# A change to a kernel

A Trainium2 kernel in raw Bass. Each change is traced through the code before it is run; then its result is given, and at the end why.

## The inputs

From the reference program:

~~~python
D_MODEL = 1024
BATCH = 1
SEQ = 256
DEPTH = 2
N_MEM = 256
HEAD_DIM = 64
EPS = 1e-6
MASK_VALUE = -1e9
LB_FLOOR = 1e-30
FOX_W = D_MODEL // 4
FOX_H = FOX_W // HEAD_DIM
FOX_BLOCK = 128
HG_W = D_MODEL // 4
HG_H = HG_W // HEAD_DIM
HG_K = HEAD_DIM
HG_V = HEAD_DIM
HG_CHUNK = 64
M2_W = D_MODEL // 2
M2_P = HEAD_DIM
M2_H = M2_W // M2_P
M2_G = 2
M2_N = 128
M2_CONV = 4
M2_CHUNK = 128
M2_CONV_CH = M2_W + 2 * M2_G * M2_N
D_MIX = FOX_W + HG_W + M2_W
IN_SPLITS = (FOX_W, FOX_W, FOX_W, FOX_H, HG_W, HG_W, HG_W, HG_W, M2_W, M2_CONV_CH, M2_H)
D_IN = 3 * FOX_W + FOX_H + 4 * HG_W + M2_W + M2_CONV_CH + M2_H
XA_H = 4
XA_D = D_MODEL // XA_H
D_FF = 128 * ((8 * D_MODEL // 3 + 127) // 128)
N_EXPERTS = 8
TOP_K = 2
MOE_BLOCK = 128
N_DENSE = (DEPTH + 1) // 2
N_MOE = DEPTH // 2
kernel_name = 'hybrid_fox_hgrn2_ssd_moe_trunk'
~~~

The reference program's inputs, by name, type and shape:

~~~text
x: float32 [1, 256, 1024]
mem: float32 [1, 256, 1024]
mix_norm_w: float32 [2, 1024]
w_in: float32 [2, 1024, 3340]
fox_f_bias: float32 [2, 4]
fox_norm_w: float32 [2, 256]
hg_lb_raw: float32 [2, 256]
hg_norm_w: float32 [2, 256]
m2_conv_w: float32 [2, 4, 1024]
m2_conv_b: float32 [2, 1024]
m2_dt_bias: float32 [2, 8]
m2_a_log: float32 [2, 8]
m2_d: float32 [2, 8]
m2_norm_w: float32 [2, 512]
w_out: float32 [2, 1024, 1024]
xa_norm_w: float32 [2, 1024]
xa_mem_norm_w: float32 [2, 1024]
xa_w_q: float32 [2, 1024, 1024]
xa_w_kv: float32 [2, 1024, 2048]
xa_w_o: float32 [2, 1024, 1024]
ffn_norm_w: float32 [2, 1024]
ffn_w1: float32 [1, 1024, 5632]
ffn_w2: float32 [1, 2816, 1024]
moe_router: float32 [1, 1024, 8]
moe_w1: float32 [1, 8, 1024, 5632]
moe_w2: float32 [1, 8, 2816, 1024]
final_norm_w: float32 [1024]
~~~

## The kernel

This version passes the check below. Parts that the changes do not touch are left out, as marked.

~~~python
from contextlib import ExitStack
import numpy as np
import concourse.bass as bass
from concourse import mybir
ALU = mybir.AluOpType
ACT = mybir.ActivationFunctionType
F32 = mybir.dt.float32
F32R = mybir.dt.float32r
U32 = mybir.dt.uint32
AX = mybir.AxisListType
P = 128
D = 1024
S = 256
NT = S // P
KT = D // P
DEPTH = 2
DFF = 2816
NF = DFF // P
NE = 8
DH = 64
FOX_H, HG_H, M2_H = 4, 4, 8
EPS = 1e-6
# ... lines 23 to 44 left out
LIGHT = P // 2
WHOLE = (4, 5, 6, 8, 9)
WHOLE2 = 3
def unit_chunks(u):
    return (2 * u, 2 * u + 1) if u < NF // 2 else (W1_CHUNKS + u - NF // 2,)
def turns():
# ... lines 51 to 64 stand in the diff
        ("z", "R"), ("xk0", "T"), ("xk1", "T"), ("xv0", "R"), ("out0", "R"), ("out1", "R"), ("xv1", "R"),
        ("xq0", "T"), ("xq1", "T"), ("xo0", "R"), ("xo1", "R"))
PIDX = {name: i for i, (name, _) in enumerate(PROJ)}
PAIRS = {"out0": "out1", "xo0": "xo1"}
CHUNKS = [(a, c) for name, _ in PROJ if name not in PAIRS.values()
# ... lines 70 to 77 left out
for _l in range(DEPTH):
    for _name, _w in _PER_LAYER:
        PCOL[_name, _l] = (_n, _n + _w)
        _n += _w
for _name, _w in (("lb_raw", 4), ("router", KT * NE), ("final_w", D)):
    PCOL[_name] = (_n, _n + _w)
    _n += _w
# ... lines 85 to 91 stand in the diff
NCONST = _n
def constants():
    r = np.arange(P)
    upto = (r[:, None] <= r[None, :]).astype(np.float32)
    one = np.ones((P, P), np.float32)
# ... lines 97 to 103 stand in the diff
    return np.concatenate([p.astype(np.float32) for p in parts], axis=1)
def level_masks():
    r = np.arange(P)
    masks = [r[:, None] == r[None, :]]
    for half in LEVELS:
        same = (r[:, None] // (2 * half)) == (r[None, :] // (2 * half))
        masks.append(same & ((r[:, None] // half) % 2 == 0) & ((r[None, :] // half) % 2 == 1))
    return np.stack(masks, axis=1).astype(np.uint32).reshape(P, -1)
def build(nc, x, mem, par, con, lvl, lin_w, ffn_w, out):
    groups = []
    for layer in range(DEPTH):
# ... lines 115 to 120 left out
    def evac_count(g):
        return sum(by_dve(q) == by_dve(g) for q in groups[:GI[g] + 1] if q[0] != "w1")
    def chunk0(layer, name=None):
# ... lines 124 to 131 left out
    with ExitStack() as ctx:
        def sb(name, shape, dt=F32):
            return ctx.enter_context(nc.sbuf_tensor(name, shape, dt))[:]
        def sem(name):
            return ctx.enter_context(nc.semaphore(name))
# ... lines 137 to 139 left out
        def over(name, at, n):
            return nc.alloc_sbuf_tensor_at(name, [P, n], F32R, offset=arena_at + 4 * at)[:]
# ... lines 142 to 149 left out
        xTh, xTl = sb("xTh", [P, KT, S], F32R), sb("xTl", [P, KT, S], F32R)
# ... lines 151 to 154 left out
        XG = P + LIGHT
# ... lines 156 to 179 left out
        def carve(at, *shape):
            n = int(np.prod(shape))
            assert at + n <= ARENA, at + n
            v = arena[:, at:at + n]
            if len(shape) == 1:
                return v
            names = "abcd"[:len(shape)]
            return v.rearrange(f"p ({' '.join(names)}) -> p {' '.join(names)}",
                               **{c: s for c, s in zip(names[1:], shape[1:])})
        def const(name):
            return consts[:, CCOL[name][0]:CCOL[name][1]]
        def par_(name, layer=None):
            a, b = PCOL[name if layer is None else (name, layer)]
            return params[:, a:b]
# ... lines 194 to 236 left out
        xnh, xnl = (over(name, at, NT * D).rearrange("p (t d) -> p t d", t=NT)
# ... lines 238 to 240 left out
        yHh, yHl = (over(name, at + (NF - D // P) * P, D) for name, at in (("yHh", 0), ("yHl", NF * P)))
# ... lines 242 to 244 left out
        lgated = carve(13056, 2, S)
        sel = over("sel", 13568, NT * 2 * P).rearrange("p (t s) -> p t s", t=NT)
# ... lines 247 to 255 stand in the diff
                          for name, at in (("lastLh", 0), ("lastLl", D)))
        squared = nc.alloc_sbuf_tensor_at("squared", [P, NT, D], F32, offset=mT_at + 4 * 2 * D)[:]
# ... lines 258 to 279 left out
        ssq = small_(20)
        rstd = small_(20)
        lg = small_(NT * NE).rearrange("p (t e) -> p t e", e=NE)
        top8 = small_(NT * 8).rearrange("p (t e) -> p t e", e=8)
        idx8 = small_(NT * 8).rearrange("p (t e) -> p t e", e=8)
        idxf = small_(NT * 8).rearrange("p (t e) -> p t e", e=8)
        gd = small_(NT)
# ... lines 287 to 305 left out
        pb = ctx.enter_context(nc.psum_tensor("pb", [P, 8, 512], F32))[:]
# ... lines 307 to 316 left out
        xn_ready = sem("xn_ready")
# ... lines 318 to 321 left out
        rows_ready = sem("rows_ready")
# ... lines 323 to 325 left out
        ss_ready = sem("ss_ready")
        rs_ready = sem("rs_ready")
        lin_act = sem("lin_act")
        lin_dve = sem("lin_dve")
# ... lines 330 to 383 left out
        g_ready = sem("g_ready")
        hT_hi = sem("hT_hi")
# ... lines 386 to 392 stand in the diff
        routed_ok = sem("routed_ok")
        x_loaded = [sem(f"x_loaded{i}") for i in range(XRING)]
# ... lines 395 to 419 left out
        last_hi = sem("last_hi")
        last_lo = sem("last_lo")
# ... lines 422 to 429 stand in the diff
        fin_ready = sem("fin_ready")
        fin_weighted = sem("fin_weighted")
# ... lines 432 to 457 left out
        def projected(eng, name, layer):
            eng.wait_ge(w_used, last_chunk(layer, name) + 1)
# ... lines 460 to 462 left out
        def rows_no(layer, what):
            i = ("mix", "mem", "heads", "m2", "xa", "ffn").index(what)
            return 6 * layer + i + (1 if layer and i else 0)
# ... lines 466 to 473 left out
        def _(sp):
            sp.dma_start(h[:, :, :], x.rearrange("b (t p) d -> p (b t) d", p=P)).then_inc(x_in, 16)
            early = CCOL["iota"][0]
            sp.dma_start(consts[:, 0:early], con[:, 0:early]).then_inc(first_in, 16)
            columns = PCOL["router"][0]
            sp.dma_start(params[:, 0:columns], par[:, 0:columns]).then_inc(first_in, 16)
            def load(n, src):
                if n >= RING:
                    sp.wait_ge(w_used, n - RING + 1)
                sp.dma_start(raw[:, n % RING, 0:width(n)], src[:, 0:width(n)]).then_inc(slot_loaded[n % RING], 16)
            for layer in range(DEPTH):
                for c in range(LIN_CHUNKS):
                    load(chunk0(layer, PROJ[0][0]) + c, lin_w[layer * LIN_CHUNKS + c])
                    if layer == 0 and c == RING + 3:
                        sp.dma_start(lmask[:, :, :].rearrange("p a b -> p (a b)"), lvl).then_inc(masks_in, 16)
                    if layer == 0 and c == RING - 1:
                        sp.dma_start(consts[:, early:], con[:, early:]).then_inc(tables_in, 16)
                        sp.dma_start(params[:, columns:], par[:, columns:]).then_inc(tables_in, 16)
# ... lines 492 to 494 left out
            sp.wait_ge(xa_o, 8)
            def load_experts(p):
                ids = {}
                for n, (kind, i, c) in enumerate(STREAM):
                    at = p * NSTREAM + n
                    if at >= XRING:
                        sp.wait_ge(w_used, MOE0 + at - XRING + 1)
# ... lines 502 to 508 stand in the diff
                        q = column(kind, i)
                        ids[kind, i] = sp.value_load(eid[0:1, q:q + 1].bitcast(U32), min_val=0, max_val=NE - 1)
                    e = ids.get((kind, i), 0)
                    slot = landed(p, n)[0]
                    sp.dma_start(xraw_slots[slot], ffn_w[1 + e, c]).then_inc(x_loaded[slot], 16)
            load_experts(0)
            sp.wait_ge(routed_ok, 1)
# ... lines 516 to 518 left out
            for t in range(NT):
                sp.wait_ge((fin_ready, fin_act)[t], 1)
                sp.dma_start(out.rearrange("b (t p) d -> p (b t) d", p=P)[:, t, :], xn[:, t, :]).then_inc(out_sent, 16)
            sp.wait_ge(out_sent, 16 * NT)
        @block.gpsimd
        def _(pool):
            pool.wait_ge(first_in, 32)
            roots = [0]
            def root(cols):
                pool.wait_ge(ss_ready, roots[0] + 1)
# ... lines 529 to 531 left out
                nc.gpsimd.tensor_tensor(rs, ss, const("minus_half")[:, 0:n].rearrange("p (t c) -> p t c", t=NT),
                                        ALU.pow).then_inc(rs_ready, 1)
            def root_rows():
                pool.wait_ge(ss_ready, roots[0] + 1)
                roots[0] += 1
                nc.gpsimd.tensor_tensor(rstd[:, 0:NT], ssq[:, 0:NT], const("minus_half")[:, 0:NT],
                                        ALU.pow).then_inc(rs_ready, 1)
# ... lines 539 to 564 left out
            def root_tile(t):
                pool.wait_ge(ss_ready, roots[0] + 1)
                roots[0] += 1
                nc.gpsimd.tensor_tensor(rstd[:, t:t + 1], ssq[:, t:t + 1], const("minus_half")[:, 0:1],
                                        ALU.pow).then_inc(rs_ready, 1)
# ... lines 570 to 586 left out
        def _(act):
# ... lines 588 to 599 left out
            def mean_square(src, by_dve=True):
                if by_dve:
                    squares[0] += 1
                    act.wait_ge(rows_ready, squares[0])
                squared_no[0] += 1
                nc.scalar.activation(sq[:, 1, :], src[:, 1, :], ACT.Square, scale=D ** -0.5,
                                     accum_out=ssq[:, 1:2]).then_inc(sq_act, 1)
            def square_tile(t, c=slice(0, D)):
                squares[0] += 1
                squared_no[0] += 1
                act.wait_ge(rows_ready, squares[0])
                nc.scalar.activation(xn[:, t, c], h[:, t, c], ACT.Square, scale=D ** -0.5,
                                     accum_out=ssq[:, t:t + 1]).then_inc(sq_act, 1)
            act.wait_ge(x_in, 16)
            mean_square(h, False)
            def scaled_unit(t, root):
                act.wait_ge(rs_ready, root)
                nc.scalar.activation(xn[:, t, 0:P], const("ident"), ACT.Copy, scale=rstd[:, t:t + 1]).then_inc(xn_act, 1)
# ... lines 618 to 634 left out
            def take(name, layer, *ops):
# ... lines 636 to 638 left out
                for dst, a, z, func, scale, one in ops:
                    src = pb[:, b:b + 2, a:z] if one is None else pb[:, b + one, a:z]
# ... lines 641 to 652 left out
            for layer in range(DEPTH):
# ... lines 654 to 672 left out
                    turn_out_tile(layer, "mix", mix_w, 1)
                split_to(gate0 + HRING)
                act.wait_ge(mem_in, 16 * (layer + 1))
# ... lines 676 to 683 stand in the diff
                act.wait_ge(xn_ready, rows_no(layer, "mem") + 1)
                for dst, odd, at in ((Qf, 0, 64), (Qf, 1, 0), (Kf, 0, 96), (Kf, 1, 32)):
                    rows = slice(at, at + 32)
                    unit = const("ident")[rows, at:at + 1].unsqueeze(2).to_broadcast([32, FOX_H // 2, S])
# ... lines 688 to 693 left out
                act.wait_ge(lin_act, evac_count(("hq_hf", layer)))
# ... lines 695 to 697 left out
                for one, dst, scale in ((0, Qf, DH ** -0.5), (1, Kf, 1.0)):
                    src = pb[:, bank("fq_fk", layer) + one, :].rearrange("p (a s) -> p a s", a=FOX_H // 2)
# ... lines 700 to 723 left out
                units = [const("units")[:, i:i + 1] for i in range(4)]
                sums = pb[:, 7, :].rearrange("p (r s) -> p r s", r=2)
                nc.scalar.activation(Qm, sums, ACT.Identity, scale=units[0], bias=units[1])
                nc.scalar.activation(Km, sums, ACT.Identity, scale=units[2], bias=units[3]).then_inc(m2_rows, 1)
# ... lines 728 to 735 left out
                def last_tap(i):
                    cw, cb = par_("conv_w", layer), par_("conv_b", layer)
                    act.wait_ge(lin_act, evac_count((f"xbc{i}", layer)))
# ... lines 739 to 831 left out
                split_to(last_chunk(layer, "xo1") + 1)
                if layer == DEPTH - 1:
                    nc.scalar.activation(rank_before, const("before"), ACT.Copy)
# ... lines 835 to 840 stand in the diff
                    turn_out_tile(layer, "ffn", par_("ffn_w", layer), t)
                after("xo1", layer)
                if layer == 0:
                    for j in range(NF // 2):
# ... lines 845 to 847 left out
                        nc.scalar.activation(silu[:, j % 2, :, :], pb[:, b:b + 2, 0:S], ACT.Silu).then_inc(silu_ready, 1)
                        act.wait_ge(g_ready, j + 1)
# ... lines 850 to 862 stand in the diff
            def experts(p):
                w = par_("ffn_w", 1)
                done = [HRING if p == 0 else HOMES]
                def splits_through(n):
                    while done[0] < NSPLIT and (done[0] < HOMES or SPLIT[done[0] - HOMES] <= n):
                        split_high(p, done[0])
                        done[0] += 1
                def first_hi_of(kind):
                    for r in (range(4) if kind == "H" else (4,)):
                        act.wait_ge(first_gathered, 5 * p + r + 1)
                        for k in (range(2 * r, 2 * r + 2) if kind == "H" else range(KT)):
                            if kind == "H":
                                src = pb[:, 4 + r, (k % 2) * P:(k % 2 + 1) * P]
# ... lines 876 to 882 left out
                def gathered_hi(i, phase):
                    for b in range(2):
                        act.wait_ge(gathered, (p * (PAIRS_E - 1) + i - 1) * 4 + 2 * phase + b + 1)
                        for x in range(2):
                            k = 4 * phase + 2 * b + x
                            src = pb[:, 3 * b, x * XG:(x + 1) * XG]
# ... lines 889 to 915 left out
                for a, (full, light) in enumerate(turns()):
# ... lines 917 to 924 left out
                    if full:
                        if u < NF // 2:
                            act.wait_ge(w_used, unit_end(p, "H", i, u))
# ... lines 928 to 930 left out
                        if u == UNITS - 1:
                            act.wait_ge(selT_ready, nth(p, i))
                            act.wait_ge(w_used, unit_end(p, "H", i, u))
# ... lines 934 to 959 left out
                nc.scalar.activation(lastLh[:, 512:D], pb[:, 5, :], ACT.Copy, scale=gs[:, 1:2]).then_inc(last_hi, 1)
# ... lines 961 to 976 left out
            act.wait_ge(rs_ready, 8 * DEPTH)
            nc.scalar.activation(xn[:, 1, :], xn[:, 1, :], ACT.Copy, scale=rstd[:, 1:2]).then_inc(fin_act, 1)
        @block.tensor
        def _(pe):
            ident = const("ident")
            upto, after, before, ones = const("upto"), const("after"), const("before"), const("ones")
# ... lines 983 to 987 left out
            def turn(no, rows, parts=range(4)):
                pe.wait_ge(xn_ready, rows + 1)
# ... lines 990 to 996 left out
            def turn_tile(layer, what, t):
                for b in range(4):
                    if what == "mix" and t and b >= 2:
                        pe.wait_ge(xT_lo, turn_no(layer, what) + b - 1)
                    for i in range(2):
                        k = 2 * b + i
# ... lines 1003 to 1008 stand in the diff
                nc.tensor.matmul(o, lh, rl, start=False, stop=False)
                return nc.tensor.matmul(o, ll, rh, start=False, stop=last)
            def parts(n):
                return whi[:, n % HRING, 0:width(n)], wlo[:, n % RING, 0:width(n)]
            def columns_ready(layer, what, k, t=0):
                count = 2 * (k // 2) + 2 if what == "ffn" else 4 * t + k // 2 + 1
                pe.wait_ge(xT_lo, turn_no(layer, what) + count)
# ... lines 1016 to 1029 left out
            def project(name, layer, act_in, chunks=(0, 1), norm=None):
                g = GI[name, layer]
                prev = groups[g - 2]
                if 0 in chunks and g >= 2 and prev[0] != "w1":
                    pe.wait_ge(lin_dve if by_dve(prev) else lin_act, evac_count(prev))
# ... lines 1035 to 1059 left out
            for layer in range(DEPTH):
# ... lines 1061 to 1063 left out
                else:
                    pe.wait_ge(xn_ready, rows_no(layer, "mix") + 1)
# ... lines 1066 to 1068 left out
                    pe.wait_ge(xn_ready, rows_no(layer, "mix") + 2)
# ... lines 1070 to 1086 left out
                pe.wait_ge(lin_act, evac_count(("fq_fk", layer)))
# ... lines 1088 to 1093 left out
                    nc.tensor.matmul(b[:, 0:P], ident, const("neg"), start=False, stop=True)
                    nc.tensor.matmul(b[:, P:3 * P], Qf[:, hd, P:S], Kf[:, hd, :], start=True, stop=False)
                    mm = nc.tensor.matmul(b[:, 2 * P:3 * P], ident, const("neg"), start=False, stop=True)
# ... lines 1097 to 1108 left out
                    nc.tensor.matmul(o[:, 0:P], Wm[:, 0, rnd, :], const("after"), start=True, stop=True)
# ... lines 1110 to 1209 left out
                def attend(hd):
                    if hd % 2:
                        pe.wait_ge(lin_act, evac_count((f"xq{hd // 2}", layer)))
# ... lines 1213 to 1249 left out
                project("xo0", layer, X, (0,))
                project("xo1", layer, X, (0,))
                pe.wait_ge(xa_ol, 2 * layer + 2)
# ... lines 1253 to 1259 stand in the diff
                turn_tile(layer, "ffn", 1)
                if layer == 0:
# ... lines 1262 to 1298 left out
                    second_product(W2_CHUNKS - 2, 1)
                    second_product(W2_CHUNKS - 1, 1)
# ... lines 1301 to 1319 stand in the diff
            nc.tensor.matmul(pb[:, 2, NE:2 * NE], rank_ones, routed_r[:, 0, :], start=True, stop=False)
            nc.tensor.matmul(pb[:, 2, NE:2 * NE], rank_before, routed_r[:, 1, :], start=False,
# ... lines 1322 to 1324 left out
                             stop=True).then_inc(rt_rank, 1)
            def experts(p):
# ... lines 1327 to 1332 stand in the diff
                            o, s, at = pb[:, 3, k * LIGHT:(k + 1) * LIGHT], slice(P, XG), KT
                        for t in range(NT):
                            for i, part in enumerate((xnh, xnl)):
# ... lines 1336 to 1391 left out
                def first_product(kind, i, j):
# ... lines 1393 to 1403 left out
                    for c in range(2):
                        if j == 0:
                            if i == 0:
                                pe.wait_ge(first_lo, 5 * p + (2 * c + 2 if kind == "H" else 5))
# ... lines 1408 to 1410 left out
                        for kk in range(KT // 2):
                            k = c * (KT // 2) + kk
                            first, last = k == 0, k == KT - 1
# ... lines 1414 to 1423 left out
                def second_product(kind, i, c, halves=range(2)):
# ... lines 1425 to 1437 left out
                    for k in range(2):
                        f = 2 * c + k
                        first, last = f == 0, f == NF - 1
# ... lines 1441 to 1464 left out
                def turn_light(i, j):
# ... lines 1466 to 1468 left out
                    for f in range(2):
                        mm = nc.tensor.transpose(pb[:, 7, f * LIGHT:(f + 1) * LIGHT],
                                                 lgated[0:LIGHT, j % 2, f * P:(f + 1) * P], ident[0:LIGHT, 0:LIGHT])
                    mm.then_inc(lhid_turned, 1)
                def last_bank(half, t):
# ... lines 1474 to 1480 stand in the diff
                        i, u = full
                        if u < NF // 2:
                            first_product("H", i, u)
                        else:
                            second_product("H", i, u - NF // 2).then_inc(w_used, 1)
# ... lines 1486 to 1537 left out
        def _(dve):
            chain, split = [0], [0]
            V = nc.vector
            def link(ins):
                chain[0] += 1
                ins.then_inc(dve_c, 1)
                dve.wait_ge(dve_c, chain[0])
            def split_to(n):
                while split[0] <= min(n, MOE0 - 1):
# ... lines 1547 to 1549 left out
                    V.tensor_tensor(wlo[:, m % RING, c], raw[:, m % RING, c], whi[:, m % HRING, c].bitcast(F32),
                                    ALU.subtract).then_inc(lo_ready, 1)
# ... lines 1552 to 1554 left out
            norms, squares = [0], [0]
            def root():
                norms[0] += 1
                dve.wait_ge(rs_ready, norms[0])
# ... lines 1559 to 1590 left out
            def square_tile1(c, at):
                link(V.scalar_tensor_tensor(out=xn[:, 1, c], in0=h[:, 1, c], scalar=1.0 / D, in1=h[:, 1, c],
                                            op0=ALU.mult, op1=ALU.mult, accum_out=ssq[:, at:at + 1]))
            def squares_of_tile():
                squares[0] += 1
                dve.wait_ge(sq_act, squares[0])
            def scaled_unit(t):
                root()
                V.tensor_scalar(xn[:, t, 0:P], const("ident"), rstd[:, t:t + 1], None, ALU.mult).then_inc(xn_ready, 1)
            def bc(ap, n):
                return ap.unsqueeze(2).to_broadcast([P, ap.shape[1], n])
            def split_low(p, i):
                n = SPLIT[i]
                slot = landed(p, n)[0]
                dve.wait_ge(hi_ready, split_no(p, n) + 1)
                V.tensor_tensor(xlo_slots[slot], xraw_slots[slot], high_home(p, n).bitcast(F32),
                                ALU.subtract).then_inc(lo_ready, 1)
            def add_rows(name, layer, half):
                projected(dve, name, layer)
                b = bank(name, layer)
                for t in (1, 0):
                    hh = h[:, t, half * 512:(half + 1) * 512]
                    V.tensor_tensor(hh, hh, pb[:, b + t, :], ALU.add).then_inc(lin_dve if t == 0 else (
# ... lines 1614 to 1625 left out
            ins.then_inc(xn_ready, 1)
            for layer in range(DEPTH):
# ... lines 1628 to 1645 left out
                else:
# ... lines 1647 to 1649 left out
                    V.tensor_scalar(ssq[:, 1:2], ssq[:, 1:2], EPS, None, ALU.add).then_inc(ss_ready, 1)
                    turn_out_tile(layer, "mix", mix_w, 0, range(2, 4))
                    scaled_unit(1)
                    turn_out_tile(layer, "mix", mix_w, 1)
                split_to(gate0 + HRING)
                dve.wait_ge(mem_in, 16 * (layer + 1))
# ... lines 1656 to 1664 stand in the diff
                    V.memset(Kl, 0.0)
                after("gate_small", layer)
                dve.wait_ge(lin_act, evac_count(("gate_small", layer)))
# ... lines 1668 to 1676 left out
                def convolve(half):
                    dve.wait_ge(lin_act, evac_count((f"xbc{half}", layer)))
# ... lines 1679 to 1838 left out
                V.tensor_tensor(xn[:, :, 256:512], xn[:, :, 256:512], gate, ALU.mult).then_inc(xn_ready, 1)
# ... lines 1840 to 1849 left out
                V.tensor_scalar(ss[:, :, 8:10], ss[:, :, 8:10], 1.0 / 256, EPS, ALU.mult, ALU.add).then_inc(ss_ready, 1)
# ... lines 1851 to 1855 left out
                ins.then_inc(xn_ready, 1)
# ... lines 1857 to 1863 left out
                dve.wait_ge(lin_dve, evac_count(("out1", layer)))
# ... lines 1865 to 1874 left out
                def softmax_scale(hd):
# ... lines 1876 to 1878 left out
                    V.tensor_tensor(Px[:, c, :], Px[:, c, :], bc(rinv[:, c], S), ALU.mult).then_inc(xa_pn, 1)
# ... lines 1880 to 1882 left out
                def outputs_lo(i):
                    dve.wait_ge(xa_oh, 2 * layer + i + 1)
                    V.tensor_tensor(xTl[:, 4 * i:4 * i + 4, :].rearrange("p (b a) s -> p b (a s)", a=2),
                                    pb[:, 4 + 2 * i:6 + 2 * i, :],
                                    xTh[:, 4 * i:4 * i + 4, :].rearrange("p (b a) s -> p b (a s)", a=2).bitcast(F32),
                                    ALU.subtract).then_inc(xa_ol, 1)
# ... lines 1889 to 1905 left out
                if layer == DEPTH - 1:
                    V.memset(keys, -1.0)
                    split_low(0, 0)
                def add_tile(t, half):
                    hh = h[:, t, half * 512:(half + 1) * 512]
                    return V.tensor_tensor(hh, hh, pb[:, bank(f"xo{half}", layer) + t, :], ALU.add)
# ... lines 1912 to 1917 stand in the diff
                square_tile1(slice(0, 512), 2)
                squares_of_tile()
                V.tensor_scalar(ssq[:, 0:1], ssq[:, 0:1], EPS, None, ALU.add).then_inc(ss_ready, 1)
                norms[0] += 1
                projected(dve, "xo1", layer)
                add_tile(1, 1).then_inc(lin_dve, 1)
                dve.wait_ge(lin_dve, evac_count(("xo1", layer)))
                square_tile1(slice(512, D), 3)
                V.scalar_tensor_tensor(out=ssq[:, 1:2], in0=ssq[:, 2:3], scalar=EPS, in1=ssq[:, 3:4], op0=ALU.add,
                                       op1=ALU.add).then_inc(ss_ready, 1)
                turn_out_tile(layer, "ffn", par_("ffn_w", layer), 0, range(1))
                scaled_unit(1)
                for b in range(4):
                    turn_out_tile(layer, "ffn", par_("ffn_w", layer), 1, (b,))
                    if b < 3:
                        turn_out_tile(layer, "ffn", par_("ffn_w", layer), 0, (b + 1,))
                after("xo1", layer)
                if layer == 0:
                    for j in range(NF // 2):
# ... lines 1937 to 1943 left out
                        V.tensor_tensor(hTl[:, 2 * j:2 * j + 2, :], gated[:, j % 2, :, :],
                                        hTh[:, 2 * j:2 * j + 2, :].bitcast(F32), ALU.subtract).then_inc(hT_lo, 1)
                    split_to(chunk0(0) + FFN_CHUNKS - 3 + HRING)
                    def add_tile(t):
                        hh = h[:, t, :].rearrange("p (n c) -> p n c", c=512)
                        return V.tensor_tensor(hh, hh, pb[:, 2 * t:2 * t + 2, :], ALU.add)
                    dve.wait_ge(tile0_done, 2)
                    add_tile(0).then_inc(rows_ready, 1)
                    squares_of_tile()
                    V.tensor_scalar(ssq[:, 0:1], ssq[:, 0:1], EPS, None, ALU.add).then_inc(ss_ready, 1)
# ... lines 1954 to 1981 stand in the diff
                for t in range(NT):
                    ins = V.tensor_scalar(sel[:, t, 0:P], const("iota"), scalars[t], None, ALU.is_equal)
# ... lines 1984 to 1995 left out
            def first_lo_of(p, kind):
                w = par_("ffn_w", 1)
                for r in (range(4) if kind == "H" else (4,)):
                    dve.wait_ge(first_hi, 5 * p + r + 1)
                    for k in (range(2 * r, 2 * r + 2) if kind == "H" else range(KT)):
                        if kind == "H":
                            low, src, s = xgHl, pb[:, 4 + r, (k % 2) * P:(k % 2 + 1) * P], slice(0, P)
                        else:
                            low, src, s = xgLl, pb[:, 3, k * LIGHT:(k + 1) * LIGHT], slice(P, XG)
                        ins = V.scalar_tensor_tensor(out=low[:, k, :], in0=src, scalar=w[:, k:k + 1],
# ... lines 2006 to 2017 stand in the diff
            link(V.max_index(eid.bitcast(U32), sorted_keys, keys))
            V.tensor_copy(eidf, eid.bitcast(U32)).then_inc(sorted_ok, 1)
            V.tensor_scalar(excess[:, 0:1], sorted_keys[:, 0:1], -(NE * P + NE - 0.5), None, ALU.add)
            V.tensor_scalar(excess[:, 1:2], sorted_keys[:, 3:4], -(NE * LIGHT + NE - 0.5), None, ALU.add)
# ... lines 2022 to 2027 stand in the diff
            def in_order(dst, src):
                for t in range(NT):
                    ins = V.tensor_tensor(picked[:, t, :, :], slot_of, src[:, t, :].unsqueeze(1).to_broadcast([P, NE, NE]),
# ... lines 2031 to 2048 left out
            def experts(p):
# ... lines 2050 to 2071 left out
                def hidden_lo(i, j):
# ... lines 2073 to 2075 left out
                    V.tensor_tensor(xhTl[:, 2 * j:2 * j + 2, :], pb[:, 6, 0:S].rearrange("p (f s) -> p f s", f=2),
                                    xhTh[:, 2 * j:2 * j + 2, :].bitcast(F32), ALU.subtract).then_inc(hT_lo, 1)
                def light_hidden_lo(i, j):
                    dve.wait_ge(lhT_hi, pair_no(p, i, j))
                    V.tensor_tensor(xhL[:, 2 * j:2 * j + 2, 1, :], pb[:, 7, 0:P].rearrange("p (f s) -> p f s", f=2),
                                    xhL[:, 2 * j:2 * j + 2, 0, :].bitcast(F32), ALU.subtract).then_inc(lhT_lo, 1)
# ... lines 2082 to 2088 left out
                for a, (full, light) in enumerate(turns()):
# ... lines 2090 to 2097 left out
                    if full:
# ... lines 2099 to 2104 left out
                        if u == UNITS - 1:
                            dve.wait_ge(yH_hi, nth(p, i))
                            V.scalar_tensor_tensor(out=yHl.rearrange("p (a c) -> p a c", a=2), in0=pb[:, 1:3, :],
                                                   scalar=gs[:, 0:1],
                                                   in1=yHh.rearrange("p (a c) -> p a c", a=2).bitcast(F32),
                                                   op0=ALU.mult, op1=ALU.subtract).then_inc(yH_lo, 1)
# ... lines 2111 to 2172 left out
def kernel(**inputs):
# ... lines 2174 to 2218 left out
    ffn = np.stack([swiglu(a["ffn_w1"][0], a["ffn_w2"][0], False)] +
# ... lines 2220 to 2233 left out
~~~

## The check

Each version is built for the chip and then run in the instruction-level simulator with its race detector on. The run must end, and the outputs must be finite and agree with the reference within bounds. A version can fail by a data race, a semaphore race, a deadlock, NaN or inf, wrong values, a read of memory that it has not written, or a refusal by the build. The simulator fills memory that was never written with NaN and refuses most reads of bytes that still belong to an earlier tile. The race detector takes semaphore waits and drains, with what follows from them, as order. Queue order serves between TensorE's matmuls and transposes, except in the row-tile case below; on another engine it does not order a compute instruction's write after an earlier compute instruction's read, whatever the distance. It also counts as data races, when nothing orders them, two engines on one PSUM bank and 32-partition quadrant, reads included; two matmuls from different row tiles of one tiling mode into one bank and quadrant; and two Pool instructions in which different Q7 cores both read or both write the same 16 partitions, the cores being counted from each operand's start partition. A wait on an engine's compute instruction covers its earlier compute instructions. Most reads of SBUF or PSUM bytes last written under another tensor's name are refused, padding included.

## Change 1, to the kernel above

~~~diff
--- before.py
+++ after.py
@@ -51,14 +51,14 @@
     total = PAIRS_E * UNITS
     return [((divmod(a, UNITS) if a < total else None), (divmod(a - LAG, UNITS) if a >= LAG else None))
             for a in range(total + LAG)]
-def whole(kind, c):
+def whole(kind, i, c):
     if c >= W1_CHUNKS:
         return kind == "H" and c < W1_CHUNKS + WHOLE2
-    return kind == "H" and c % 2 == 1 and c // 2 in WHOLE
+    return kind == "H" and c % 2 == 1 and (c // 2 in WHOLE or i == c // 2 == 0)
 STREAM = [(kind, at[0], c) for step in turns() for kind, at in zip("HL", step) if at
           for c in unit_chunks(at[1])]
 SIDX = {chunk: n for n, chunk in enumerate(STREAM)}
-SPLIT = [n for n, (kind, _, c) in enumerate(STREAM) if not whole(kind, c)]
+SPLIT = [n for n, chunk in enumerate(STREAM) if not whole(*chunk)]
 SPLIT_NO = {n: i for i, n in enumerate(SPLIT)}
 NSTREAM, NSPLIT = len(STREAM), len(SPLIT)
 PROJ = (("gate_small", "R"), ("hq_hf", "T"), ("fq_fk", "T"), ("fv_hi", "R"), ("xbc0", "T"), ("xbc1", "T"),
@@ -85,7 +85,7 @@
 NPAR = _n
 CCOL = {}
 _n = 0
-for _name, _w in (("ident", P), ("minus_half", 20), ("iota", P), ("pair", NE), ("units", 4), ("neg", P), ("upto", P),
+for _name, _w in (("ident", P), ("minus_half", 20), ("iota", P), ("units", 4), ("neg", P), ("upto", P),
                   ("ones", P), ("after", P), ("m2mask", 3 * P), ("before", P), ("restart", 2 * S)):
     CCOL[_name] = (_n, _n + _w)
     _n += _w
@@ -97,7 +97,6 @@
     row = [(np.arange(P)[:, None] % 32 == i) * 1.0 for i in range(4)]
     restart = np.broadcast_to((np.arange(2 * S) % 64 != 0).astype(np.float32), (P, 2 * S))
     parts = [np.eye(P, dtype=np.float32), np.full((P, 20), -0.5), np.broadcast_to(np.arange(P), (P, P)),
-             (r[:, None] % NE == np.arange(NE)[None, :]) & (r[:, None] < 2 * NE),
              np.concatenate([row[0] - row[2], row[1] + row[3], row[3] - row[1], row[0] + row[2]], axis=1),
              (upto - np.eye(P)) * NEG, upto, one, (r[:, None] > r[None, :]) * 1.0,
              upto, one, upto, upto - np.eye(P), restart]
@@ -247,9 +246,9 @@
         selT = over("selT", 14080, 2 * S).rearrange("p (e s) -> p e s", e=2)
         rank_before, rank_ones = over("rank_before", 14592, P), over("rank_ones", 14592 + P, P)
         routed_r = over("routed_r", 14592 + 2 * P, NT * NE).rearrange("p (t e) -> p t e", e=NE)
-        lgT = carve(14864, S)
+        hT = carve(0, NT, KT, P)
         RAW6 = 15392
-        router_parts = over("router_parts", 17440, KT * 2 * NE).rearrange("p (k a e) -> p k a e", a=2, e=NE)
+        router_w = carve(17440, KT, NE)
         yLh, yLl = (nc.alloc_sbuf_tensor_at(name, [P, D], F32R, offset=xT_at + 4 * (2 * NF * LIGHT + at))[:]
                     for name, at in (("yLh", -2 * D), ("yLl", -D)))
         lastLh, lastLl = (nc.alloc_sbuf_tensor_at(name, [P, D], F32R, offset=mT_at + 4 * at)[:]
@@ -386,7 +385,10 @@
         hT_lo = sem("hT_lo")
         xn_hi = sem("xn_hi")
         xn_lo = sem("xn_lo")
-        router_split = sem("router_split")
+        router_scaled = sem("router_scaled")
+        h_turned = sem("h_turned")
+        hT_act = sem("hT_act")
+        hT_dve = sem("hT_dve")
         rank_tables = sem("rank_tables")
         rt_sum = sem("rt_sum")
         rt_rank = sem("rt_rank")
@@ -422,8 +424,6 @@
         last_spread = sem("last_spread")
         last_added = sem("last_added")
         ffn_added = sem("ffn_added")
-        rt_cols = sem("rt_cols")
-        rt_copied = sem("rt_copied")
         rt_lg = sem("rt_lg")
         rt_d = sem("rt_d")
         rt_e = sem("rt_e")
@@ -502,7 +502,7 @@
                     elif 2 <= at < 2 + RING:
                         sp.wait_ge(w_used, MOE0 + at - 2 - RING + 1)
                     elif at == XRING - 1:
-                        sp.wait_ge(xn_lo, 2)
+                        sp.wait_ge(xn_lo, 3)
                     if (kind, i) != ("H", 0) and (kind, i) not in ids:
                         if len(ids) == 0:
                             sp.wait_ge(sorted_ok, 1)
@@ -676,8 +676,6 @@
                 mean_square(memrows, False)
                 if layer == 0:
                     act.wait_ge(tables_in, 32)
-                    nc.scalar.activation(router_parts[:, :, 0, :], par_("router").rearrange("p (k e) -> p k e", e=NE),
-                                         ACT.Copy).then_inc(router_split, 1)
                 take("gate_small", layer, (gate, 0, 256, ACT.Silu, 1.0, None),
                      (raw12, 256, 268, ACT.Copy, 1.0, None))
                 take("hq_hf", layer, (cols(hqT), 0, 512, ACT.Silu, 1.0, 0), (cols(hfT), 0, 512, ACT.Copy, 1.0, 1))
@@ -835,6 +833,8 @@
                     nc.scalar.activation(rank_ones, const("ones"), ACT.Copy).then_inc(rank_tables, 1)
                     split_high(0, 0)
                 square_tile(0)
+                if layer == DEPTH - 1:
+                    break
                 split_to(last_chunk(layer, "xo1") + 2)
                 scaled_unit(0, 8 * layer + 6)
                 for t in range(NT):
@@ -850,13 +850,21 @@
                         nc.scalar.activation(hTh[:, 2 * j:2 * j + 2, :], gated[:, j % 2, :, :],
                                              ACT.Copy).then_inc(hT_hi, 1)
                     split_to(chunk0(0) + FFN_CHUNKS - 3 + HRING)
-            for t in range(NT):
-                if t:
-                    act.wait_ge(xn_ready, rows_no(1, "ffn") + 1)
+            def rows_hi(t):
+                act.wait_ge(rs_ready, 8 * (DEPTH - 1) + 6 + t)
                 nc.scalar.activation(xnh[:, t, :], h[:, t, :], ACT.Copy, scale=rstd[:, t:t + 1]).then_inc(xn_hi, 1)
-            act.wait_ge(rt_cols, 1)
-            nc.scalar.activation(lgT[0:2 * NE, :], pb[0:2 * NE, 0, 0:S], ACT.Copy).then_inc(rt_copied, 1)
+            def columns_of(t, k, n):
+                src = pb[:, 4 + 2 * t + k // 4, 0:n * P].rearrange("p (k s) -> p k s", k=n)
+                nc.scalar.activation(hT[:, t, k:k + n, :], src, ACT.Copy).then_inc(hT_act, 1)
+            act.wait_ge(h_turned, 1)
+            columns_of(0, 0, 4)
+            rows_hi(0)
             split_high(0, 1)
+            act.wait_ge(h_turned, 3)
+            columns_of(1, 0, 4)
+            act.wait_ge(h_turned, 4)
+            columns_of(1, 4, 2)
+            rows_hi(1)
             split_high(0, 2)
             act.wait_ge(rt_d, 1)
             nc.scalar.activation(ge, gd, ACT.Exp).then_inc(rt_e, 1)
@@ -1003,6 +1011,11 @@
                         mm = nc.tensor.matmul(pb[:, tile_bank(what, t, b), i * P:(i + 1) * P],
                                               h[:, t, k * P:(k + 1) * P], xn[:, t, 0:P], start=True, stop=True)
                     mm.then_inc(turned, 1)
+            def turn_rows(t, half):
+                for i in range(4):
+                    k = 4 * half + i
+                    mm = nc.tensor.transpose(pb[:, 4 + 2 * t + half, i * P:(i + 1) * P], h[:, t, k * P:(k + 1) * P], ident)
+                mm.then_inc(h_turned, 1)
             def split_product(o, lhs, rhs, first, last):
                 (lh, ll), (rh, rl) = lhs, rhs
                 nc.tensor.matmul(o, lh, rh, start=first, stop=False)
@@ -1253,7 +1266,13 @@
                 rows_product("xo0", layer, X, 1, 0)
                 rows_product("xo1", layer, X, 1, 0).then_inc(tile0_done, 1)
                 rows_product("xo0", layer, X, 1, 1)
+                if layer == DEPTH - 1:
+                    pe.wait_ge(rows_ready, 3 * DEPTH)
+                    turn_rows(0, 0)
+                    turn_rows(0, 1)
                 rows_product("xo1", layer, X, 1, 1)
+                if layer == DEPTH - 1:
+                    break
                 pe.wait_ge(xn_act, layer + 1)
                 turn_tile(layer, "ffn", 0)
                 pe.wait_ge(xn_ready, rows_no(layer, "ffn") + 1)
@@ -1301,19 +1320,23 @@
             def keep_going(n):
                 for i in range(n):
                     nc.tensor.matmul(pb[:, 5, 0:P], ident, ident, start=True, stop=True)
-            pe.wait_ge(router_split, 2)
-            for k in range(KT):
-                columns_ready(1, "ffn", k, 1)
-                w = router_parts[:, k, :, :].rearrange("p a e -> p (a e)")
-                nc.tensor.matmul(pb[0:2 * NE, 0, 0:S], w, xTh[:, k, :], start=(k == 0), stop=False)
-                mm = nc.tensor.matmul(pb[0:2 * NE, 0, 0:S], w, xTl[:, k, :], start=False, stop=(k == KT - 1))
-            mm.then_inc(rt_cols, 1)
-            pe.wait_ge(rt_copied, 1)
+            pe.wait_ge(lin_dve, evac_count(("xo0", DEPTH - 1)))
+            turn_rows(1, 0)
+            pe.wait_ge(lin_dve, evac_count(("xo1", DEPTH - 1)))
+            turn_rows(1, 1)
+            pe.wait_ge(router_scaled, 1)
             for t in range(NT):
-                mm = nc.tensor.matmul(pb[:, 4, t * NE:(t + 1) * NE], lgT[0:2 * NE, t * P:(t + 1) * P],
-                                      const("pair")[0:2 * NE, :], start=True, stop=True)
-            mm.then_inc(rt_lg, 1)
-            keep_going(8)
+                for k in range(KT):
+                    if k == 0:
+                        pe.wait_ge(hT_act, t + 1)
+                    if t and k == 4:
+                        pe.wait_ge(hT_act, 3)
+                    if k == (6 if t else 4):
+                        pe.wait_ge(hT_dve, t + 1)
+                    mm = nc.tensor.matmul(pb[:, 4 + 2 * t, 0:NE], hT[:, t, k, :], router_w[:, k, :],
+                                          start=(k == 0), stop=(k == KT - 1))
+                mm.then_inc(rt_lg, 1)
+            keep_going(4)
             pe.wait_ge(rank_tables, 1)
             pe.wait_ge(rt_sum, 1)
             nc.tensor.matmul(pb[:, 2, 0:NE], rank_before, routed_r[:, 0, :], start=True, stop=True)
@@ -1327,6 +1350,8 @@
                 def gather_first(kind):
                     pe.wait_ge(sel_ready, 5 * p + (1 if kind == "H" else 2))
                     for k in range(KT):
+                        if kind == "H" and p == 0 and k % 4 == 0:
+                            pe.wait_ge(xn_lo, 2 + k // 4)
                         if kind == "H":
                             o, s, at = pb[:, 4 + k // 2, (k % 2) * P:(k % 2 + 1) * P], slice(0, P), 2
                         else:
@@ -1474,7 +1499,6 @@
                     return pb[:, (0, 3, 6, 7)[2 * half + t], :]
                 if p == 0:
                     keep_going(4)
-                    pe.wait_ge(xn_lo, 2)
                 gather_first("H")
                 for a, (full, light) in enumerate(turns()):
                     if full:
@@ -1656,9 +1680,8 @@
                 normalise(memrows)
                 if layer == 0:
                     dve.wait_ge(tables_in, 32)
-                    dve.wait_ge(router_split, 1)
-                    V.tensor_tensor(router_parts[:, :, 1, :], par_("router").rearrange("p (k e) -> p k e", e=NE),
-                                    router_parts[:, :, 0, :].bitcast(F32), ALU.subtract).then_inc(router_split, 1)
+                    V.tensor_tensor(router_w, par_("router").rearrange("p (k e) -> p k e", e=NE),
+                                    bc(par_("ffn_w", 1), NE), ALU.mult).then_inc(router_scaled, 1)
                 V.memset(xraw[:, :, 0:3], 0.0)
                 if layer == 0:
                     V.memset(Ql, 0.0)
@@ -1912,6 +1935,8 @@
                 dve.wait_ge(tile0_done, 2 * layer + 1)
                 add_tile(0, 0)
                 add_tile(0, 1).then_inc(rows_ready, 1)
+                if layer == DEPTH - 1:
+                    break
                 projected(dve, "xo0", layer)
                 add_tile(1, 0).then_inc(lin_dve, 1)
                 dve.wait_ge(lin_dve, evac_count(("xo0", layer)))
@@ -1954,28 +1979,45 @@
                     scaled_unit(0)
                     dve.wait_ge(w_used, chunk0(0) + FFN_CHUNKS)
                     add_tile(1).then_inc(rows_ready, 1)
-            def rows_lo(t):
+            def rows_lo(t, c=slice(0, D)):
                 dve.wait_ge(xn_hi, t + 1)
-                V.scalar_tensor_tensor(out=xnl[:, t, :], in0=h[:, t, :], scalar=rstd[:, t:t + 1],
-                                       in1=xnh[:, t, :].bitcast(F32), op0=ALU.mult, op1=ALU.subtract).then_inc(xn_lo, 1)
-            rows_lo(0)
-            dve.wait_ge(rt_lg, 1)
-            link(V.tensor_copy(lg, pb[:, 4, 0:NT * NE].rearrange("p (t e) -> p t e", e=NE)))
-            for t in range(NT):
+                V.scalar_tensor_tensor(out=xnl[:, t, c], in0=h[:, t, c], scalar=rstd[:, t:t + 1],
+                                       in1=xnh[:, t, c].bitcast(F32), op0=ALU.mult, op1=ALU.subtract).then_inc(xn_lo, 1)
+            iota8 = const("iota")[:, 0:NE]
+            def highest_two(t):
+                dve.wait_ge(rt_lg, t + 1)
+                link(V.tensor_copy(lg[:, t, :], pb[:, 4 + 2 * t, 0:NE]))
                 link(V.max(top8[:, t, :], lg[:, t, :]))
                 link(V.max_index(idx8[:, t, :].bitcast(U32), top8[:, t, :], lg[:, t, :]))
-                ins = V.tensor_copy(idxf[:, t, :], idx8[:, t, :].bitcast(U32))
-            link(ins)
-            iota8 = const("iota")[:, 0:NE]
-            for t in range(NT):
+                link(V.tensor_copy(idxf[:, t, :], idx8[:, t, :].bitcast(U32)))
                 V.tensor_scalar(oh[:, t, :], iota8, idxf[:, t, 0:1], None, ALU.is_equal)
-                ins = V.tensor_scalar(lg[:, t, :], iota8, idxf[:, t, 1:2], None, ALU.is_equal)
-            link(ins)
+                link(V.tensor_scalar(lg[:, t, :], iota8, idxf[:, t, 1:2], None, ALU.is_equal))
+            last = DEPTH - 1
+            squares_of_tile()
+            V.tensor_scalar(ssq[:, 0:1], ssq[:, 0:1], EPS, None, ALU.add).then_inc(ss_ready, 1)
+            projected(dve, "xo0", last)
+            add_tile(1, 0).then_inc(lin_dve, 1)
+            dve.wait_ge(lin_dve, evac_count(("xo0", last)))
+            square_tile1(slice(0, 512), 2)
+            dve.wait_ge(h_turned, 2)
+            V.tensor_copy(hT[:, 0, 4:KT, :], pb[:, 5, :].rearrange("p (k s) -> p k s", k=4)).then_inc(hT_dve, 1)
+            rows_lo(0)
+            projected(dve, "xo1", last)
+            add_tile(1, 1).then_inc(lin_dve, 1)
+            dve.wait_ge(lin_dve, evac_count(("xo1", last)))
+            square_tile1(slice(512, D), 3)
+            V.scalar_tensor_tensor(out=ssq[:, 1:2], in0=ssq[:, 2:3], scalar=EPS, in1=ssq[:, 3:4], op0=ALU.add,
+                                   op1=ALU.add).then_inc(ss_ready, 1)
+            norms[0] += 2
+            dve.wait_ge(h_turned, 4)
+            V.tensor_copy(hT[:, 1, 6:KT, :],
+                          pb[:, 7, 2 * P:4 * P].rearrange("p (k s) -> p k s", k=2)).then_inc(hT_dve, 1)
+            highest_two(0)
+            highest_two(1)
             V.tensor_tensor(routed_r, oh, lg, ALU.add).then_inc(rt_sum, 1)
+            rows_lo(1, slice(0, 512))
             link(V.tensor_tensor(routed, oh, lg, ALU.add))
             link(V.tensor_scalar(routed, routed, -4.0 * S, 4.0 * S, ALU.mult, ALU.add))
-            V.tensor_tensor(gd, top8[:, :, 1], top8[:, :, 0], ALU.subtract).then_inc(rt_d, 1)
-            rows_lo(1)
             dve.wait_ge(rt_rank, 1)
             link(V.tensor_tensor(pos, routed, pb[:, 2, 0:NT * NE].rearrange("p (t e) -> p t e", e=NE), ALU.add))
             def select_full(scalars):
@@ -2006,12 +2048,13 @@
                                                      in1=xgh[:, k, s].bitcast(F32), op0=ALU.mult, op1=ALU.subtract)
                     ins.then_inc(first_lo, 1)
             select_full([pos[:, t, 0:1] for t in range(NT)]).then_inc(sel_ready, 1)
+            rows_lo(1, slice(512, D))
+            link(V.tensor_tensor(gd, top8[:, :, 1], top8[:, :, 0], ALU.subtract))
+            V.tensor_tensor(gd, gd, rstd[:, 0:NT], ALU.mult).then_inc(rt_d, 1)
+            first_lo_of(0, "H")
             split_low(0, 1)
-            first_lo_of(0, "H")
-            split_low(0, 2)
             dve.wait_ge(rt_rank, 2)
             counts = pb[:, 3, 0:NE]
-            iota8 = const("iota")[:, 0:NE]
             link(V.scalar_tensor_tensor(out=keys[:, 1:NE], in0=counts[:, 1:NE], scalar=float(NE), in1=iota8[:, 1:NE],
                                         op0=ALU.mult, op1=ALU.add))
             link(V.max(sorted_keys, keys))
@@ -2022,6 +2065,7 @@
             link(V.tensor_scalar(excess[:, 2:3], counts[:, 0:1], -(P + 0.5), None, ALU.add))
             link(V.tensor_reduce(most, excess, AX.X, ALU.max))
             V.tensor_scalar(over_flag.bitcast(U32), most, 0.0, None, ALU.is_gt).then_inc(routed_ok, 1)
+            split_low(0, 2)
             dve.wait_ge(sorted_ok, 1)
             link(V.tensor_tensor(slot_of, iota8.unsqueeze(1).to_broadcast([P, NE, NE]),
                                  eidf.unsqueeze(2).to_broadcast([P, NE, NE]), ALU.is_equal))
~~~

### Trace

1. Hunks, in order:
- `whole` takes `i`; `SPLIT` loses (H,0,1).
- Constant "pair" goes from `CCOL` and from `parts`.
- `lgT` and `router_parts` go. `hT = carve(0, NT, KT, P)` is 2048 words at arena 0; `router_w = carve(17440, KT, NE)` is 64 words.
- Semaphores `router_scaled`, `h_turned`, `hT_act`, `hT_dve` come; `router_split`, `rt_cols`, `rt_copied` go.
- SP: the wait at `XRING - 1` becomes `xn_lo` 3.
- ACT: the router split goes; a break in layer 1; `rows_hi` and `columns_of` on PSUM banks 4, 6, 7.
- PE: `turn_rows` onto banks 4 to 7; a break; router matmuls in plain fp32 into banks 4 and 6; per-half `xn_lo` waits in `gather_first`.
- DVE: scaled router weights; a break; the layer-1 tail rewritten with copies from banks 5 and 7, `highest_two`, `rows_lo` in halves, `gd` scaled by `rstd`, and `split_low` moved.

2. Split list. `i == c // 2 == 0` with `c % 2 == 1` holds only for i=0, c=1. The stream opens (H,0,0), (H,0,1), (H,0,2), so `SPLIT` goes from 0,1,2 to 0,2,3. ACT's `split_high(0, 1)` now needs chunk 2, for which SP waits on `w_used` at MOE0 - RING + 1 instead of having a slot outside the ring. Can that close a cycle? Those counts come from linear products that PE issues without waiting for this ACT split, in the printed lines. No cycle shows. Whether hidden code calls `whole` with two arguments is left out.

3. Constants. "pair" sat between "iota" and "units", and its `parts` entry sat between iota and the units rows. Both go together, so the later columns still line up. Its only printed reader, the second router matmul, goes as well.

4. Router weights. `par_("ffn_w", 1)` is [P,8], `bc` gives [P,8,8], and the router parameter viewed as k,e is [P,8,8]. The `ffn_w` columns lie before `PCOL["router"]`, in the first parameter load; the router columns come under `tables_in`, awaited at 32. `router_w` is written and read under the arena's name. PE waits `router_scaled` 1. The address 17440 is where `router_parts` lived over the same span of the program. Closed.

5. Arithmetic. Logits are now h times (weight × router), without `rstd`. A positive per-row factor keeps the order of the top two, and `gd` is multiplied by `rstd[:, 0:NT]` before the exponential. The DVE reads of `rstd` follow `xn_hi` 2, which ACT raises after `rs_ready` 8+6+1 = 15. The values agree.

6. First transposes. PE waits `rows_ready` 3*DEPTH = 6, then reads `h[:, 0, :]`. Printed increments include xo tile 0 in each layer and two dense tiles in layer 0; the out-projection increment is in a partly hidden line, at one per layer. That makes 1+1+2 in layer 0 and 1+1 in layer 1, which is 6. The target banks 4 and 5 held cross-attention outputs; `outputs_lo` reads them and PE has waited `xa_ol` 2*layer + 2. Closed as far as printed.

7. `turn_rows` banks: `4 + 2 * t + half`. The four calls fill 4, 5, 6, 7 and raise `h_turned` to 1, 2, 3, 4. Columns i=0..3 of each bank hold k = 4*half+i.

8. Tile 0 readers. ACT waits `h_turned` 1 and `columns_of(0, 0, 4)` reads bank 4, columns 0:512. DVE waits `h_turned` 2 and reads `pb[:, 5, :]`. These are different banks, so no overlap. The router matmul into bank 4 waits `hT_act` 1 at k=0, after ACT's read; k=4 waits `hT_dve` 1. Good.

9. Tile 1 readers. ACT: `act.wait_ge(h_turned, 3)`, `columns_of(1, 0, 4)` reads bank 4+2+0 = 6. Then `act.wait_ge(h_turned, 4)` and `columns_of(1, 4, 2)`, whose source is `pb[:, 4 + 2 * t + k // 4, 0:n * P]` = bank 4+2+1 = 7, columns 0:256, all 128 partitions. DVE: `dve.wait_ge(h_turned, 4)` and `V.tensor_copy(hT[:, 1, 6:KT, :], pb[:, 7, 2 * P:4 * P]...)`, bank 7, columns 256:512, all 128 partitions. The bytes are disjoint, but bank and quadrants are the same. Is anything ordering the two reads?

10. Search for an edge from ACT to DVE: ACT's read raises `hT_act` to 3. Only PE waits on `hT_act`. After the read ACT issues `rows_hi(1)`, raising `xn_hi` to 2, which DVE awaits only in `rows_lo(1, ...)`, after `highest_two(1)`, long after its copy. Before its copy DVE's waits are `xn_hi` 1, `w_used`, `lin_dve` and `h_turned` 4; `xn_hi` 1 comes from `rows_hi(0)`, which ACT issues before `columns_of(1, ...)`.

11. Search for an edge from DVE to ACT: the copy raises `hT_dve` to 2, awaited by PE at t=1, k=6. Between its wait on `h_turned` 4 and its bank-7 read ACT waits on nothing. `rs_ready` 15 comes after that read and depends on DVE's `ss_ready`, which precedes the copy. So neither direction has an edge; both reads are released by the one PE increment. The PSUM page of the Trainium skill says ScalarE and VectorE reads in one bank and quadrant collide even at disjoint columns. The check counts reads too.

12. Remaining places. `router_w` at t=1 writes bank 6 after `hT_act` 2, which is ACT's bank-6 read; k=4 waits `hT_act` 3 and k=6 `hT_dve` 2, so data order is right. `highest_two(t)` reads bank 4 then 6 after `rt_lg` t+1; `keep_going` writes bank 5, whose DVE read was awaited through `hT_dve` 1.

13. `xn_lo` counts 1 for tile 0, 2 and 3 for tile 1's halves. `gather_first` waits 2 at k=0 and 3 at k=4. DVE raises 3 right after `select_full`, with no need of the gather, so this does not block. `first_lo_of(0, "H")` now precedes `split_low(0, 1)`; its `first_hi` counts need only the gather. `norms[0] += 2` matches the two roots skipped.

14. Weighing: routing values, counts and shapes hold in the printed lines. The fault is the pair of bank-7 reads by ACT and DVE, both gated solely by `h_turned` 4, unordered on every schedule. It is met in the layer-1 tail, before any output is written. The forecast is a data race through a PSUM bank conflict.

Verdict before the run: it fails with a data race (chance of passing: 4 in 100).

### Result

The version failed with a data race.

~~~text
PsumBankConflict: PSUM bank conflict (core 0): DVE READ(pb) and the earlier Activation READ(pb) both use PSUM bank 7, partitions 0-31, and nothing orders them: the earlier instruction is Activation instruction #398 and engine DVE is only synchronized with Activation instructions through #395.
Prior Instruction I-4257 : ACT Activation wait:S[h_turned]>=4 out=[dt.float32@arena_set+1536:[[17600, 128], [1, 256]]] in=[dt.float32@pb_set+3584:[[4096, 128], [1, 256]], 0, 1, 0] func=ActivationFunctionType.Copy  update:S[hT_act]++1
Current Instruction I-19493 : DVE TensorCopy wait:S[h_turned]>=4 out=[dt.float32@arena_set+1792:[[17600, 128], [1, 256]]] in=[dt.float32@pb_set+3840:[[4096, 128], [1, 256]]]  update:S[hT_dve]++1
~~~

## Trying a fix

Steps 9 to 11 found this fault: Activation #398 is `columns_of(1, 4, 2)`, and the DVE TensorCopy is the `hT[:, 1, 6:KT, :]` copy, both reading bank 7 after `h_turned` 4. DVE, covered only through Activation #395, needs ACT's third `hT_act` increment first.

~~~diff
--- before.py
+++ after.py
@@ -2011,4 +2011,5 @@
             norms[0] += 2
             dve.wait_ge(h_turned, 4)
+            dve.wait_ge(hT_act, 3)
             V.tensor_copy(hT[:, 1, 6:KT, :],
                           pb[:, 7, 2 * P:4 * P].rearrange("p (k s) -> p k s", k=2)).then_inc(hT_dve, 1)
~~~

The third `hT_act` increment belongs to ACT's bank-7 read, so the DVE copy now follows it. No printed line makes that read need this copy: its inputs come from `h_turned` 4, `rs_ready` 14 and the split, and DVE already needed `hT_act` 3 through `rt_lg` 2. A cycle is therefore unlikely. The remaining risk is a second fault later in the rewritten tail, in arena reuse or moved splits, that the early stop hid. Chance of passing: 85 in 100.

The patched version passed the check.

The run confirms that a DVE wait on `hT_act` 3 removes the conflict, and no later fault showed in the simulator; the patched version was not run on a chip. The patch cures the fault and gives up the overlap of the two bank-7 reads, which the rule forbids. `act.wait_ge(hT_dve, 2)` before `columns_of(1, 4, 2)` would, by the printed lines, order them the other way.

## Why change 1 failed

The deciding rule is the check's: two engines on one bank and quadrant, reads included, need an order. Before the change the router's PSUM results had one reader each: ACT took bank 0 into `lgT`, and DVE took bank 4.

The Trainium skill's PSUM page measured ScalarE-read against VectorE-read in one bank and quadrant, disjoint columns too: an error and mostly wrong data. On the chip the data are at risk when the two reads overlap in time.

The trace in hindsight. The forecast was right; steps 9 to 11 decide the case and hold in the missing edge.

Step 10's list in "DVE's waits are `xn_hi` 1, `w_used`, `lin_dve` and `h_turned` 4" is incomplete: `squares_of_tile()` also waits `sq_act`, raised by an earlier ACT square, and `h_turned` 2 is awaited before. Neither orders the pair.

Step 12 is false in "`router_w` at t=1 writes bank 6": `router_w` is the SBUF operand; the matmul writes the bank.

Step 5 is too wide in "The DVE reads of `rstd` follow `xn_hi` 2": that holds for the `gd` product and `rows_lo(1, ...)`, while `rows_lo(0)` reads `rstd[:, 0:1]` after `xn_hi` 1, which ACT raises after `rs_ready` 14. Step 13 is false in "its `first_hi` counts need only the gather": ACT reaches `first_hi_of` only after `split_high(0, 2)` and its wait on `rt_d` 1, which DVE raises before `first_lo_of(0, "H")`. Neither slip bears on the fault.

Step 2 on the split stream, and step 6 on the out-projection's `rows_ready` count, rested on left-out lines. The patched version keeps both parts, and the check found no fault there.

To carry over. When a change shares the evacuation of one PSUM bank and quadrant between ScalarE and VectorE, look for an order between the two readers, direct or through another engine, or give each its own bank or its own quadrants; disjoint columns do not separate them.
